# A change to a kernel

A Trainium2 kernel in Tile. Each change is traced through the code before it is run; then its result is given, and at the end why.

## The inputs

From the reference program:

~~~python
D_MODEL = 1024
BATCH = 1
SEQ = 256
DEPTH = 2
HEAD_DIM = 64
ROPE_THETA = 10000.0
A_Q_HEADS = 8
A_KV_HEADS = 2
A_WINDOW = 128
A_BLOCK = 128
B_Q_HEADS = 8
B_Q_RANK = 256
B_IDX_HEADS = 8
B_IDX_DIM = HEAD_DIM
B_TOPK_MAX = 256
B_QBLOCK = 128
C_HEADS = 16
C_BLOCK = 256
C_TOPK = 3
C_QCHUNK = 16
D_FF = 4 * D_MODEL
N_EVEN = (DEPTH + 1) // 2
N_ODD = DEPTH // 2
DN_ALPHA = (2 * DEPTH) ** 0.25
DN_BETA = (8 * DEPTH) ** -0.25
LN_EPS = 1e-5
RMS_EPS = 1e-6
AB_WIDTHS = (A_Q_HEADS * HEAD_DIM, A_KV_HEADS * HEAD_DIM, A_KV_HEADS * HEAD_DIM,
             B_Q_RANK, HEAD_DIM, HEAD_DIM, B_IDX_DIM, B_IDX_HEADS)
AB_IN_WIDTH = sum(AB_WIDTHS)
AB_MIX_WIDTH = (A_Q_HEADS + B_Q_HEADS) * HEAD_DIM
C_WIDTH = C_HEADS * HEAD_DIM
kernel_name = "hybrid_swa_dsa_moba_deepnorm_adaln"
_drawn_inputs = setup_inputs
def setup_inputs(seed: int = 0) -> dict:
    key = jax.random.key(seed)
    ks = jax.random.split(key, 20)
    f32 = jnp.float32
    n = lambda k, shp, s: jax.random.normal(k, shp, f32) * s
    D = D_MODEL
    return {
        "x": n(ks[0], (BATCH, SEQ, D), 1.0),
        "c": n(ks[1], (BATCH, D), 1.0),
        "positions": jnp.broadcast_to(jnp.arange(SEQ, dtype=jnp.int32)[None, :], (BATCH, SEQ)),
        "ab_w_in": n(ks[2], (N_EVEN, D, AB_IN_WIDTH), D ** -0.5),
        "ab_q_norm": 1.0 + n(ks[3], (N_EVEN, B_Q_RANK), 0.02),
        "ab_w_uq": n(ks[4], (N_EVEN, B_Q_RANK, B_Q_HEADS * HEAD_DIM), B_Q_RANK ** -0.5),
        "ab_w_uiq": n(ks[5], (N_EVEN, B_Q_RANK, B_IDX_HEADS * B_IDX_DIM), B_Q_RANK ** -0.5),
        "ab_sinks": n(ks[6], (N_EVEN, A_Q_HEADS), 1.0),
        "ab_w_out": n(ks[7], (N_EVEN, AB_MIX_WIDTH, D), AB_MIX_WIDTH ** -0.5 * DN_BETA),
        "c_w_in": n(ks[8], (N_ODD, D, 3 * C_WIDTH), D ** -0.5),
        "c_w_out": n(ks[9], (N_ODD, C_WIDTH, D), C_WIDTH ** -0.5 * DN_BETA),
        "ada_w": n(ks[10], (DEPTH, 2, D, 3 * D), 0.1 * D ** -0.5),
        "ada_b": n(ks[11], (DEPTH, 2, 3 * D), 0.02),
        "ln_g": 1.0 + n(ks[12], (DEPTH, 2, D), 0.02),
        "ln_b": n(ks[13], (DEPTH, 2, D), 0.02),
        "mlp_w1": n(ks[14], (DEPTH, D, D_FF), D ** -0.5),
        "mlp_w2": n(ks[15], (DEPTH, D_FF, D), D_FF ** -0.5 * DN_BETA),
    }
def setup_inputs(seed=0):
    import zlib
    import numpy as np
    out = dict(_drawn_inputs(seed))
    spreads = {}
    factors = {'ab_q_norm': 8.0, 'ab_sinks': 8.0}
    for name, (base, spread) in spreads.items():
        noise = np.random.default_rng([zlib.crc32(name.encode()), seed]).standard_normal(out[name].shape)
        drawn = base * np.exp(spread * noise) if base else spread * noise
        out[name] = __import__('jax').numpy.asarray(drawn.astype(out[name].dtype))
    for name, factor in factors.items():
        out[name] = (out[name] * factor).astype(out[name].dtype)
    return out
~~~

## The kernel

This version passes the check below. Parts that the changes do not touch are left out, as marked.

~~~python
import math
from contextlib import ExitStack, contextmanager
import numpy as np
import concourse.bass as bass
import concourse.mybir as mybir
import concourse.tile as tile
from concourse._compat import with_exitstack
from concourse.masks import make_identity
F32 = mybir.dt.float32
BF16 = mybir.dt.bfloat16
F32R = mybir.dt.float32r
I32 = mybir.dt.int32
AF = mybir.ActivationFunctionType
ALU = mybir.AluOpType
P = 128
D = 1024
KT = 8
NB = 2
HD = 64
ALPHA = 4 ** 0.25
LN_EPS = 1e-5
RMS_EPS = 1e-6
NEG = -1e38
SENT = -2e38
BIG = 3e38
NTOP = 64
IW_SCALE = 8 ** -0.5 * 64 ** -0.5
S_ADAB, S_LNG, S_LNB, S_QN, S_SINK, S_INV, S_C, S_END = 0, 96, 128, 160, 162, 170, 202, 210
NRAW = 4
NSPLIT = 6
SPLITS_LATER, ADA_LATER, ROWS_LATER = 200, 300, 0
LATER = {("ci", 0, 0): -1000, ("ci", 0, 1): -1000, ("w2", 0, 15, 0): -300, ("w2", 0, 15, 1): -300, ("co", 1, 1): -300, ("wo", 2, 0): 400, ("ada", 1, 6): 600, ("ada", 1, 7): 600, "cM1": 30, "cO011": -300, "cO100": 100, "wO000": 60, "wO100": 120, "wO101": 60, "wO110": -40, "wY10": -80}
BEHIND = {("w1", 0, 1, 0): "moments0", ("w1", 0, 1, 1): "norm0", ("w2", 0, 0, 0): "norm0",
          **{("ci", j, part): "norm" for j in (2, 3) for part in range(2)}}
X_STEPS = ({8: 4, 9: 4}, 13), ({i: 1 for i in range(3, 11)}, 12)
DIRECT = {("ada", 0, 8): "wh", ("ada", 0, 9): "wh", ("ada", 0, 10): "wl", ("ada", 0, 11): "wl", ("ada", 1, 0): "wh", ("ada", 1, 1): "wl"}
BESIDE = {"a0": [2, 2, 2, 2], "a1": [2, 2, 2, 2], "b0": [2, 2, 0, 0], "b1": [1, 1, 1, 1], "c10": [3, 1, 1, 1]}
def cw_parts(value, bits, count):
    parts, rest = [], value
    for _ in range(count):
        e = math.floor(math.log2(abs(rest)))
        q = 2.0 ** (e - bits + 1)
        c = math.floor(rest / q) * q
        parts.append(c)
        rest -= c
    return parts
@with_exitstack
def trunk(ctx: ExitStack, tc, c, x, pos, small, ln, ada, w_g, w_g1, w_uq, w_out, c_in, c_out, w1, w2, out):
    nc = tc.nc
    const = ctx.enter_context(tc.tile_pool(name="const", bufs=1))
    wp = ctx.enter_context(tc.tile_pool(name="wp", bufs=NRAW))
    sp = ctx.enter_context(tc.tile_pool(name="sp", bufs=NSPLIT))
    hp = ctx.enter_context(tc.tile_pool(name="hp", bufs=1))
    work = ctx.enter_context(tc.tile_pool(name="work", bufs=1))
    psum = ctx.enter_context(tc.tile_pool(name="psum", bufs=1, space=bass.MemoryType.PSUM))
    def pa(name):
        return psum.tile([P, 512], F32, name=name, tag="a", bufs=2)
    def pb(name):
        return psum.tile([P, 512], F32, name=name, tag="b", bufs=2)
    def pc(name):
        return psum.tile([P, 512], F32, name=name, tag="c", bufs=2)
    def pd(name):
        return psum.tile([P, 512], F32, name=name, tag="d", bufs=2)
    def col(shape, name, bufs=4, dtype=F32):
        return work.tile(shape, dtype, name=name, tag=name, bufs=bufs)
    def by_tensor(key):
        return key[0] == "ada" and (key[1] == 0 and key[2] >= 8 or key[1] == 1 and key[2] < 6)
    @contextmanager
    def later(n):
        if not n:
            yield
            return
        at = tc.cur_priority
        tc.cur_priority = at + n
        yield
        tc.cur_priority = at + (tc.cur_priority - at - n)
    def ada_ss(i):
        return [("ada", i, k) for k in range(8)]
    def ada_g(i):
        return [("ada", i, 8 + j) for j in range(4)]
    plan = [tuple(int(n) if n.isdigit() else n for n in key.split("_")) for key in (
        "g_0 g1_0 ada_0_2 ada_0_3 g_1 g1_1 ada_0_4 ada_0_5 g_2 g1_2 ada_0_6 ada_0_7 g_3 g1_3 "
        "uq ada_0_8 ada_0_9 ada_0_10 ada_0_11 ada_1_0 ada_1_1 wo_0 ada_1_2 wo_1 ada_1_3 ada_1_4 "
        "ada_1_5 wo_2 wo_3 ada_1_6 ada_1_7"
    ).split()]
    def mlp_plan(l, more, room):
        more, p = list(more), [("w1", l, 0)]
        for i in range(16):
            p += [("w1", l, j) for j in {13: (14, 15), 14: ()}.get(i, (i + 1,)) if j < 16] + [("w2", l, i)]
            take = room[i]
            p += more[:take]
            more = more[take:]
        assert not more
        return p
    plan += mlp_plan(0, ada_g(1) + ada_ss(2) + ada_g(2) + ada_ss(3)[:6], [0, 0] + 6 * [2] + 2 * [1] + 4 * [2] + [0, 0])
    plan += [("ci", j) for j in range(8)] + ada_ss(3)[6:7] + [("ci", 8), ("ci", 9)] + ada_ss(3)[7:] + [("ci", 10), ("ci", 11)]
    plan += [("co", j) for j in range(4)]
    plan += mlp_plan(1, ada_g(3), [0, 0] + 4 * [1] + 10 * [0])
    place = {key: i for i, key in enumerate(plan)}
    source = {"ada": lambda i, o: ada[i, o], "g": lambda k: w_g[k], "g1": lambda k: w_g1[k], "uq": lambda: w_uq,
              "wo": lambda j: w_out[j], "ci": lambda j: c_in[j], "co": lambda j: c_out[j],
              "w1": lambda l, i: w1[l, i], "w2": lambda l, i: w2[l, i]}
    firsts = []
    raw, parts, state = {}, {}, {"next": 0, "taken": 0, "half": 0, "critical": None, "rows": None, "copied": None, "columns": None}
    def direct():
        return sum(key[0] in ("g", "g1") or key in DIRECT for key in plan[state["taken"]:state["next"] + 1])
    def fill():
        while state["next"] < len(plan) and state["next"] < state["taken"] + NRAW + direct():
            key = plan[state["next"]]
            src = source[key[0]](*key[1:])
            if key[0] in ("g", "g1"):
                cuts, tag = ((0, 712, 1424), "wl") if key[0] == "g" else ((0, 1024), "wh")
                parts[key] = []
                for lo, hi in zip(cuts, cuts[1:]):
                    t = sp.tile([P, 1024], F32, name="w_" + key[0], tag=tag)[:, :hi - lo]
                    nc.sync.dma_start(t, src[:, lo:hi])
                    parts[key].append(t)
                state["next"] += 1
                if key == ("g1", 0):
                    load_early(1)
                continue
            if key in DIRECT:
                parts[key] = [sp.tile([P, 1024], F32, name="w_ada", tag=DIRECT[key]) for _ in range(2)]
                for j, t in enumerate(parts[key]):
                    nc.sync.dma_start(t, src[:, j * D:(j + 1) * D])
                state["next"] += 1
                continue
            t = wp.tile([P, 2048], F32, name="w_" + "_".join(map(str, key)), tag="w")
            if key[:2] == ("ada", 0) and key[2] < 8:
                for j in range(2):
                    nc.sync.dma_start(t[:, j * D:(j + 1) * D], src[:, j * D:(j + 1) * D])
            else:
                nc.sync.dma_start(t[:, :src.shape[1]], src)
            raw[key] = t
            state["next"] += 1
    def split(dh, dl, src, eng=nc.vector):
        state["cast"] = nc.scalar.copy(dh, src)
        return eng.tensor_sub(dl, src, dh.bitcast(F32))
    def take():
        key = plan[state["taken"]]
        w = raw.get(key)
        if key in DIRECT:
            ada_rows(key, parts[key])
        elif w is None:
            pass
        elif key[0] == "uq":
            parts[key] = [w[:, :1024], w[:, 1024:]]
        elif by_tensor(key):
            with later(ROWS_LATER):
                ada_rows(key, [w[:, :D], w[:, D:]])
        elif key[0] == "ada":
            j = state["half"]
            with later(LATER.get(key, ADA_LATER)):
                state["half"] = ada_product(key, j, w[:, j * D:(j + 1) * D])
            if state["half"]:
                return
        else:
            cuts = (0, 1024, 2048)
            parts[key] = []
            for part, (lo, hi) in enumerate(zip(cuts, cuts[1:])):
                if key in (("w1", 0, 0), ("w1", 1, 0), ("w2", 0, 15)):
                    wh, wl = (work.tile([P, 1024], F32R, name=n, tag="q4", bufs=5) for n in ("wh", "wl"))
                elif key in (("wo", 0), ("co", 0)):
                    if lo == 0:
                        wide = [t.rearrange("p k q -> p (k q)") for t in new_hT()]
                    wh, wl = wide[0][:, lo:hi], wide[1][:, lo:hi]
                elif key == ("ci", 0):
                    if lo == 0:
                        wh, wl = (work.tile([P, 1040], F32R, name=n, tag="vv", bufs=2)[:, :1024] for n in ("wh", "wl"))
                    else:
                        wh = sp.tile([P, 1024], F32R, name="wh", tag="wh")
                        wl = work.tile([P, 6, 256], F32R, name="wl", tag="keys").rearrange("p a k -> p (a k)")[:, :1024]
                else:
                    wh = sp.tile([P, 1024], F32R, name="wh", tag="wh")[:, :hi - lo]
                    wl = sp.tile([P, 1024], F32R, name="wl", tag="wl")[:, :hi - lo]
                half = (*key, part)
                with later(LATER.get(half, SPLITS_LATER)):
                    state["split"] = split(wh, wl, w[:, lo:hi], nc.gpsimd if key[0] == "wo" else nc.vector)
                    behind(BEHIND.get(half), state["split"])
                if key[0] == "wo":
                    behind("exp", state["cast"])
                if half == ("w2", 0, 15, 1):
                    state["early"] = state["cast"]
                if key in (("ci", 0), ("ci", 1)):
                    firsts.append((state["cast"], state["split"]))
                parts[key].append((wh, wl))
        state["taken"] += 1
        fill()
    def beside(count=1):
        while count > 0 and state["taken"] < len(plan):
            key = plan[state["taken"]]
            if key[0] != "ada" and key not in [("wo", j) for j in range(4)]:
                break
            count -= (key[0] == "ada") * (1 + by_tensor(key))
            take()
    def need(key):
        while place[key] >= state["taken"]:
            take()
        if by_tensor(key):
            ada_columns()
            ada_end()
        return parts.get(key)
    def ahead(count):
        while count and state["taken"] < len(plan):
            if plan[state["taken"]][0] != "ada":
                count -= 1
            take()
    def mm3(ps, a, b, start, stop):
        return [nc.tensor.matmul(ps, a[0], b[0], start=start, stop=False),
                nc.tensor.matmul(ps, a[0], b[1], start=False, stop=False),
                nc.tensor.matmul(ps, a[1], b[0], start=False, stop=stop)]
    crow = work.tile([1, 1040], F32, name="crow", tag="vv", bufs=2)[:, :D]
    nc.sync.dma_start(crow, c)
    sm = const.tile([P, S_END], F32, name="sm")
    nc.sync.dma_start(sm, small)
    posi = const.tile([P, NB], I32, name="posi")
    nc.sync.dma_start(posi, pos)
    early = {}
    def load_early(k):
        for j in range(2):
            early[k, j] = work.tile([P, D], F32, name="early", tag="q4", bufs=5)
            nc.sync.dma_start(early[k, j], ada[0, k, :, j * D:(j + 1) * D])
    xt = []
    for b in range(NB):
        t = const.tile([P, D], F32, name=f"x{b}")
# ... lines 226 to 229 left out
    ones = work.tile([1, 1040], F32, name="ones", tag="vv", bufs=2)[:, :P]
    nc.gpsimd.memset(ones, 1.0)
    cB = const.tile([P, D], F32, name="cB")
# ... lines 233 to 236 left out
    cT = const.tile([P, KT], F32, name="cT")
    nc.scalar.activation(cT, sm[:, S_C:S_C + KT], AF.Silu)
    ident = const.tile([P, P], F32, name="ident")
    make_identity(nc, ident)
    four = const.tile([P, 1], F32, name="four")
    nc.vector.tensor_reduce(out=four, in_=ident[:, ::32], op=ALU.add, axis=mybir.AxisListType.X)
    identb = const.tile([P, P], BF16, name="identb")
    nc.gpsimd.tensor_copy(identb, ident)
    mA = const.tile([P, 256], F32, name="mA")
    mC = const.tile([P, 256], F32, name="mC")
# ... lines 247 to 254 left out
    sel = const.tile([24, KT, P], BF16, name="sel")
# ... lines 256 to 259 left out
    mhalf = const.tile([P, 1], F32, name="mhalf")
    nc.gpsimd.memset(mhalf, -0.5)
    def rsqrt(dst, src):
        state["pow"] = nc.gpsimd.tensor_tensor(out=dst, in0=src, in1=mhalf, op=ALU.pow)
    nsink = const.tile([P, 8], F32, name="nsink")
    nc.gpsimd.tensor_scalar(nsink, sm[:, S_SINK:S_SINK + 8], -1.0, None, op0=ALU.mult)
    mods = [const.tile([P, 24], F32, name=f"mod{i}") for i in range(4)]
    facA = [const.tile([P, KT], F32, name=f"facA{i}") for i in range(4)]
    facB = [const.tile([P, KT], F32, name=f"facB{i}") for i in range(4)]
    def ada_bias(key, j):
        _, i, o = key
        ch = o + 8 * j if o < 8 else 2 * o + j
        return mods[i][:, ch:ch + 1], sm[:, S_ADAB + 24 * i + ch:S_ADAB + 24 * i + ch + 1]
    def ada_product(key, j, w):
        junk = work.tile([P, D], BF16, name="junk", tag="junk", bufs=1)
        m, bias = ada_bias(key, j)
        state[key, j] = nc.vector.tensor_tensor_reduce(out=junk, in0=w, in1=cB, scale=1.0, scalar=bias,
                                                       op0=ALU.mult, op1=ALU.add, accum_out=m)
        if key[0] == "ada" and key[1:] in ((1, 6), (1, 7)):
            lates.append(state[key, j])
        if j == 1:
            ada_factors(key)
        return 1 - j
    lates = []
    def behind(what, m):
        if what in state:
            tc.add_manual_dep(m.ins, state[what].ins.name, mybir.DependencyInfo(
                mybir.DependencyClass.NoSync, mybir.DependencyReason.DATA))
    def in_turn(m):
        behind("turn", m)
        state["turn"] = m
    def ada_rows(key, w):
        ada_columns()
        ps = pa("ps_ada")
        for k in range(KT):
            g = slice(32 * (k % 4), 32 * (k % 4 + 1))
            in_turn(nc.tensor.matmul(ps[g, :256], cT[:, k:k + 1].to_broadcast([P, 32]),
                                     w[k // 4][:, 256 * (k % 4):256 * (k % 4 + 1)], start=k < 4, stop=k >= 4))
        state["rows"] = key, ps
    def ada_copy():
        ada_end()
        if state["rows"] is None:
            return
        (key, ps), state["rows"] = state["rows"], None
        rows = work.tile([P, 512], F32, name="adarows", tag="r2", bufs=8)[:, :256]
        behind("exp", nc.scalar.copy(rows, ps[:, :256]))
        state["copied"] = key, ps, rows
    def ada_columns():
        ada_end()
        ada_copy()
        if state["copied"] is None:
            return
        (key, ps, rows), state["copied"] = state["copied"], None
        for j in range(2):
            in_turn(nc.tensor.matmul(ps[:, 256 + j:257 + j], rows[:, j * P:(j + 1) * P], four, start=True, stop=True))
        state["columns"] = key, ps
    def ada_end():
        if state["columns"] is None:
            return
        (key, ps), state["columns"] = state["columns"], None
        _, i, o = key
        a, z, step = (o, o + 9, 8) if o < 8 else (2 * o, 2 * o + 2, 1)
        behind("least", nc.vector.tensor_add(mods[i][:, a:z:step], ps[:, 256:258],
                                             sm[:, S_ADAB + 24 * i + a:S_ADAB + 24 * i + z:step]))
        ada_factors(key)
# ... lines 325 to 341 left out
    def row_bcast(cols, name):
# ... lines 343 to 351 left out
        rows = work.tile([24, P], BF16, name="bcrows", tag="bcrows", bufs=2)
        nc.scalar.copy(rows, ps[:24, :P])
        r = const.tile([P, D], F32, name=name, tag=name, bufs=1)
# ... lines 355 to 360 left out
    def gate_row(i):
        need(("ada", i, 11))
        gc = col([P, KT], "gcol", 2)
        nc.vector.tensor_scalar_add(gc, mods[i][:, 16:24], 1.0)
        return row_bcast(gc, "gateB")
    def ln_rows(i):
        t = [const.tile([P, D], F32, name=n, tag=n, bufs=1) for n in ("lngB", "lnbB")]
        for j in range(2):
            nc.sync.dma_start(t[j], ln[j, i:i + 1].to_broadcast([P, D]))
        return t
    def new_hT():
        return [hp.tile([P, KT, 256], F32R, name=n, tag=n) for n in ("hTh", "hTl")]
    def modulate(src, b, i, hT):
        for h in range(2):
# ... lines 375 to 378 left out
            t = work.tile([P, 4, P], F32, name="h32", tag="r2", bufs=8)
# ... lines 380 to 389 left out
    def project(ps, hT, b, pieces, n=512):
        per = KT // 4
        for k in range(KT):
            wh, wl = need(pieces[k // 4])[k // per % 2]
            s = slice((k % per) * n, (k % per + 1) * n)
            q = slice(b * P, (b + 1) * P)
            mm3(ps[:, :n], (hT[0][:, k, q], hT[1][:, k, q]), (wh[:, s], wl[:, s]), k == 0, k == KT - 1)
    def rope(src, heads, b, dsts, eng=nc.vector):
        t1 = work.tile([P, 8, HD], F32, name="rope1", tag="r2", bufs=8)[:, :heads]
        t2 = work.tile([P, 8, HD], F32, name="rope2", tag="r2", bufs=8)[:, :heads]
        cs = cosT[:, b:b + 1, :].to_broadcast([P, heads, HD])
        lo = sinT[:, b:b + 1, :32].to_broadcast([P, heads, 32])
        hi = sinT[:, b:b + 1, 32:].to_broadcast([P, heads, 32])
        eng.tensor_mul(t1, src, cs)
        eng.tensor_mul(t2[:, :, :32], src[:, :, 32:], lo)
        eng.tensor_mul(t2[:, :, 32:], src[:, :, :32], hi)
        for d, view in dsts:
            state["vector"] = eng.tensor_add(d, view(t1), view(t2))
    plain = lambda t: t
    def evac(ps, n=512):
        t = work.tile([P, 512], F32, name="evac", tag="r2", bufs=8)
        nc.scalar.copy(t[:, :n], ps[:, :n])
        return t
    def heads_of(t):
        return t.rearrange("p (h d) -> p h d", d=HD)
    def to_T(srcs, dst):
        ps = pc("ps_T")
        for j, s in enumerate(srcs):
            nc.tensor.transpose(ps[:, j * P:(j + 1) * P], s, ident)
        for d, rows in dst:
            nc.scalar.copy(d[rows], ps[rows, :len(srcs) * P].rearrange("p (n q) -> p n q", q=P))
    def attend(b, qT, kT, vv, mask, y, apart, sinks, side=""):
# ... lines 422 to 426 left out
        for p0 in (0, 2):
            pv = pd("ps_pv")
            for half in range(2):
                ada_copy()
                pipe.append(half_step(b, p0, half, qT, kT, vv, mask, y, heads, head, sinks, negm, pv))
                advance()
                count = next(room)
                beside(count) if count else ada_columns()
                yield
    pipe = []
    def advance():
        for s in pipe[::-1]:
            if next(s, pipe) is pipe:
                pipe.remove(s)
    def drain():
        while pipe:
            advance()
    def half_step(b, p0, half, qT, kT, vv, mask, y, heads, head, sinks, negm, pv):
        nk = P * (b + 1)
        ps = pb("ps_s")
        pr = work.tile([P, 2, 256], F32, name="prob", tag="prob", bufs=3)
# ... lines 448 to 463 left out
        flat = work.tile([P, 512], F32, name="probT", tag="probT", bufs=2)[:, :2 * nk]
# ... lines 465 to 486 left out
        nc.vector.tensor_mul(yv, pv[:, :, :, :64], den.to_broadcast([P, 2, 2, HD]))
    def together(*gens):
        gens = list(gens)
        while gens:
            for g in list(gens):
                if next(g, gens) is gens:
                    gens.remove(g)
    def y_half(y, yT, h):
        ps = pc("ps_yT")
        for j in range(4):
            nc.tensor.transpose(ps[:, j * P:(j + 1) * P], y[:, (4 * h + j) * P:(4 * h + j + 1) * P], ident)
        t = evac(ps)
        split(yT[0][:, 4 * h:4 * h + 4], yT[1][:, 4 * h:4 * h + 4], t.rearrange("p (n q) -> p n q", q=P))
    def new_yT(b):
        hi = work.tile([P, KT, P], F32R, name="yTh", tag="q4", bufs=5)
        if b == 0:
            return hi, work.tile([P, KT, P], F32R, name="yTl", tag="q4", bufs=5)
        lo = work.tile([P, 1040], F32R, name="yTl", tag="vv", bufs=2)[:, :D]
        return hi, lo.rearrange("p (n q) -> p n q", n=KT)
    def out_part(ps, yT, key, kq, start, stop):
        halves = need(key)
        for k in range(4):
            wh, wl = halves[k // 2]
            s = slice((k % 2) * 512, (k % 2 + 1) * 512)
            kt = 4 * kq + k
            mm3(ps, (yT[0][:, kt], yT[1][:, kt]), (wh[:, s], wl[:, s]), start and k == 0, stop and k == 3)
    def new_z():
        return work.tile([P, D], F32, name="z", tag="w4", bufs=2), col([P, 2, 6], "stats")
    def residual(b, h, ps, gB, zst):
        z, st = zst
        s = slice(h * 512, (h + 1) * 512)
        m = nc.vector.tensor_mul(z[:, s], ps, gB[:, s])
        nc.vector.scalar_tensor_tensor(z[:, s], in0=xt[b][:, s], scalar=ALPHA, in1=z[:, s], op0=ALU.mult, op1=ALU.add)
        return m, nc.vector.bn_stats(st[:, h], z[:, s])
    def moments(st):
        mv = col([P, 2], "mv")
        nc.vector.bn_aggr(mv, st.rearrange("p a s -> p (a s)"))
        rs = col([P, 1], "rs")
        state["moments"] = nc.vector.tensor_scalar_add(rs, mv[:, 1:2], LN_EPS)
        rsqrt(rs, rs)
        return mv, rs
    def norm(b, zst):
        z, st = zst
        mv, rs = moments(st)
        state["moments%d" % b] = state["moments"]
        for h in range(2):
            s = slice(h * 512, (h + 1) * 512)
            m = nc.vector.tensor_scalar(z[:, s], z[:, s], mv[:, 0:1], rs, op0=ALU.subtract, op1=ALU.mult)
            state["norm"] = state["norm%d" % b] = m
    def new_x(zs, gb):
        for b in range(NB):
            for h in range(2):
                s = slice(h * 512, (h + 1) * 512)
                behind("vector", nc.vector.tensor_mul(xt[b][:, s], zs[b][0][:, s], gb[0][:, s]))
                yield
                behind("vector", nc.vector.tensor_add(xt[b][:, s], xt[b][:, s], gb[1][:, s]))
                yield
    def renew(finish, gb, i):
        need(("ada", i, 7))
        zs = [new_z() for b in range(NB)]
        hT = new_hT()
# ... lines 548 to 561 left out
    xT = [work.tile([P, 4, 256], F32, name=f"xT{h}", tag="w4", bufs=2) for h in range(2)]
# ... lines 563 to 567 left out
    def group(ps, b, k, hk, s):
        w = need(("g", k // 2))[k % 2]
        nc.tensor.matmul(ps[b][:, :s.stop - s.start], hk[:, b * P:(b + 1) * P], w[:, s], start=k == 0, stop=k == KT - 1)
    for k in range(KT):
        if k < 2:
            for j in range(2):
                ada_product(("ada", 0, k), j, early[k, j])
        else:
            need(("ada", 0, k))
        if k == 0:
            h32 = hp.tile([P, KT, 256], F32, name="h32", tag="hTh")
# ... lines 579 to 590 left out
    posf = const.tile([P, NB], F32, name="posf")
    m = nc.vector.tensor_copy(posf, posi)
    tc.add_manual_dep(m.ins, state[("ada", 0, 1), 1].ins.name, mybir.DependencyInfo(
        mybir.DependencyClass.NoSync, mybir.DependencyReason.DATA))
    ang = const.tile([P, NB, 32], F32, name="ang")
    for b in range(NB):
        nc.vector.tensor_scalar_mul(ang[:, b], sm[:, S_INV:S_INV + 32], posf[:, b:b + 1])
    kk = const.tile([P, NB, 32], F32, name="kk")
# ... lines 599 to 605 left out
    cosT = const.tile([P, NB, HD], F32, name="cosT")
    sinT = const.tile([P, NB, HD], F32, name="sinT")
# ... lines 608 to 614 left out
    warm = const.tile([P, 1], F32, name="warm")
    nc.scalar.activation(warm, cosT[:, 0, :1], AF.Exp)
    acc, g0 = g0, work.tile([P, 1040], F32, name="g0", tag="vv", bufs=2)
# ... lines 618 to 622 left out
    pair = work.tile([P, 4, 256], F32, name="pair", tag="pair")
    mB, cqT = pair[:, :2], pair[:, 2:]
    keys = work.tile([P, 6, 256], F32, name="keys", tag="keys")
# ... lines 626 to 629 left out
    iw = work.tile([P, NB, 8], F32, name="iw")
    vB = work.tile([P, NB, 65], F32, name="vB")
    vA = work.tile([P, NB, 2, 65], F32, name="vA")
    nc.gpsimd.memset(vB[:, :, 64:], 1.0)
    nc.gpsimd.memset(vA[:, :, :, 64:], 1.0)
    for b in range(NB):
        t = g0[b]
        sq = work.tile([P, D], BF16, name="junk", tag="junk", bufs=1)
        ss = col([P, 1], "ss")
        nc.vector.tensor_tensor_reduce(out=sq[:, :256], in0=t[:, :256], in1=t[:, :256], scale=1.0, scalar=0.0,
                                       op0=ALU.mult, op1=ALU.add, accum_out=ss)
        nc.vector.tensor_scalar(ss, ss, 1.0 / 256, RMS_EPS, op0=ALU.mult, op1=ALU.add)
        rsqrt(ss, ss)
        cqn = work.tile([P, 256], F32, name="cqn", tag="prob2", bufs=2)
        nc.vector.tensor_scalar_mul(cqn, t[:, :256], ss)
        ps = pc("ps_cq")
        for j in range(2):
            nc.tensor.transpose(ps[:, j * P:(j + 1) * P], cqn[:, j * P:(j + 1) * P], ident)
        for j in range(2):
            nc.scalar.activation(cqT[:, j, b * P:(b + 1) * P], ps[:, j * P:(j + 1) * P], AF.Copy,
                                 scale=sm[:, S_QN + j:S_QN + j + 1])
    for b in range(NB):
        t = g0[b]
        q = slice(b * P, (b + 1) * P)
        kd = work.tile([P, 4, 2, HD], F32, name="kd", tag="r2", bufs=8)[:, :2]
        rope(t[:, 256:512].rearrange("p (a t d) -> p a t d", a=2, t=2)[:, :, 0, :], 2, b,
             [(kd[:, :, 0], plain), (kd[:, :, 1], plain)])
        ps = pc("ps_kd")
        for j in range(2):
            nc.tensor.transpose(ps[:, j * P:(j + 1) * P], kd[:, j].rearrange("p a d -> p (a d)"), ident)
        for half in range(2):
            rows = slice(half * HD, (half + 1) * HD)
            nc.scalar.copy(ikT[half][rows, q], ps[rows, P:2 * P])
        for half in range(2):
            rows = slice(half * HD, (half + 1) * HD)
            nc.scalar.copy(bkT[half][rows, q], ps[rows, :P])
        nc.gpsimd.tensor_copy(vB[:, b, :64], t[:, 320:384])
        nc.vector.tensor_scalar_mul(iw[:, b], t[:, 448:456], IW_SCALE)
    def q4(name):
        return work.tile([P, 4, 256], F32, name=name, tag="q4", bufs=5)
    def to_qT(qf, dst, b):
        n = P // len(dst)
        to_T([qf[:, j * P:(j + 1) * P] for j in range(4)],
             [(d[:, :, b * P:(b + 1) * P], slice(i * n, (i + 1) * n)) for i, d in enumerate(dst)])
    iqT, aqT = q4("iqT"), q4("aqT")
    bqT = work.tile([P, 1040], F32, name="bqT", tag="vv", bufs=2)[:, :1024].rearrange("p (n q) -> p n q", n=4)
    hf = lambda t: t.rearrange("p (h q) d -> p h q d", h=2)
    def b_queries(which, b):
        ps = pa("ps_uq")
        q = slice(b * P, (b + 1) * P)
        for k in range(2):
            w = need(("uq",))[k]
            nc.tensor.matmul(ps, cqT[:, k, q], w[:, which * 512:which * 512 + 512], start=k == 0, stop=k == 1)
        return ps
    def b_rope(ps, dst, b):
        qr = work.tile([P, 8, HD], F32, name="qr", tag="r2", bufs=8)
        rope(heads_of(ps), 8, b, [(qr, plain)])
        to_qT(qr.rearrange("p h d -> p (h d)"), dst, b)
    def a_rope(ps, b):
        qr = work.tile([P, 4, 2, HD], F32, name="qr", tag="r2", bufs=8)
        rope(heads_of(ps), 8, b, [(qr.rearrange("p q h d -> p h q d"), hf)])
        to_qT(qr.rearrange("p q h d -> p (q h d)"), [aqT], b)
    def a_krope(t, b):
        kr = work.tile([P, 8, HD], F32, name="kr", tag="r2", bufs=8)
        rope(heads_of(t[:, :P]), 2, b, [(kr[:, :2], plain)])
        nc.vector.tensor_copy(vA[:, b, :, :64], heads_of(t[:, P:256]))
        ps = pc("ps_T")
        nc.tensor.transpose(ps[:, :P], kr[:, :2].rearrange("p h d -> p (h d)"), ident)
        for half in range(2):
            rows = slice(half * HD, (half + 1) * HD)
            nc.scalar.copy(akT[half][rows, b * P:(b + 1) * P], ps[rows, :P])
    def index(b):
        nk = P * (b + 1)
        m = mC[:, P:] if b == 0 else mC
        sc = work.tile([P, 256], F32, name="score", tag="prob2", bufs=2)
        first = True
        for p0 in (0, 2):
            for half in range(2):
                ps = pb("ps_i")
                rl = work.tile([P, 2, 256], F32, name="rl", tag="prob", bufs=3)
                for j in range(2):
                    nc.tensor.matmul(ps[:, j * 256:j * 256 + nk], iqT[:, p0 + j, b * P:(b + 1) * P],
                                     ikT[half][:, :nk], start=True, stop=True)
                nc.scalar.activation(rl[:, :, :nk], ps.rearrange("p (j k) -> p j k", j=2)[:, :, :nk], AF.Relu)
                for j in range(2):
                    hd = 2 * (p0 + j) + half
                    nc.vector.scalar_tensor_tensor(sc[:, :nk], in0=rl[:, j, :nk], scalar=iw[:, b, hd:hd + 1],
                                                   in1=(m if first else sc[:, :nk]), op0=ALU.mult, op1=ALU.add)
                    first = False
        return sc
    def select(b, sc):
        nk = P * (b + 1)
        m = mC[:, P:] if b == 0 else mC
        for r in range(NTOP // 8):
            mx = col([P, 8], "mx")
            nc.vector.max(out=mx, in_=sc[:, :nk])
            nc.vector.match_replace(out=sc[:, :nk], in_to_replace=mx, in_values=sc[:, :nk], imm_value=SENT)
            if r % 2 and r < NTOP // 8 - 1:
                yield
        nc.vector.scalar_tensor_tensor(mB[:, b, :nk], in0=m, scalar=SENT, in1=sc[:, :nk], op0=ALU.add, op1=ALU.subtract)
    ys = [work.tile([P, D], F32, name=f"y{b}", tag="w4", bufs=2) for b in range(NB)]
    def a_prep(b):
        a_krope(ak[b], b)
        a_rope(aq[b], b)
    def a_side(b):
        yield from attend(b, aqT, lambda p, half: akT[half], lambda kb, hd: vA[:, kb, hd // 4], mA[:, P:] if b == 0 else mA,
                          ys[b][:, :512], True, True, "a%d" % b)
    def b_side(b):
        yield from attend(b, bqT, lambda p, half: bkT[half], lambda kb, hd: vB[:, kb], mB[:, b, :P * (b + 1)], ys[b][:, 512:],
                          False, False, "b%d" % b)
    scores = [None, None]
    def index_keys(b):
        scores[b] = index(b)
    def steps(*todo):
        for f, *args in todo:
            with later(LATER.get(names[f] + str(args[0]), 0)):
                f(*args)
            yield
    def iq(b):
        b_rope(b_queries(1, b), [iqT], b)
    def bq(b):
        b_rope(b_queries(0, b), [bqT], b)
    a_prep(0)
    iq(0)
    iq(1)
    with later(40):
        for b in range(NB):
            bq(b)
    picks = {}
    def pick(b):
        if b not in picks:
            picks[b] = select(b, scores[b])
        next(picks[b], None)
    todo = {"i": index_keys, "q": bq, "s": pick, "a": a_prep, "k": iq}
    names = {f: n for n, f in todo.items()}
    st = ["a0", "i0 a1 i1 s0", "a1", "s0 s0 s0 s1", "b0", "b1"]
    side = lambda n: (a_side if n[0] == "a" else b_side)(int(n[1]))
    ops = lambda t: steps(*[(todo[n[0]], int(n[1])) for n in t.split()])
    together(side(st[0]), ops(st[1]))
    together(side(st[2]), ops(st[3]))
    def mixed_out(ys, name, i, first, second, under_first, under_second, after):
        yT, accs, zs, got = [None, None], {}, {}, {}
        got["ln"] = ln_rows(i)
        def step(s):
            op, *n = s
            b = int(n[0]) if n else 0
            if op in todo:
                with later(LATER.get(s, 0)):
                    todo[op](b)
            if op == "Y":
                if n[1] == "0":
                    yT[b] = new_yT(b)
                with later(LATER.get(name[0] + s, 0)):
                    y_half(ys[b], yT[b], int(n[1]))
                if n[1] == "1":
                    zs[b] = new_z()
            elif op == "O":
                h, kq = int(n[1]), int(n[2])
                if (b, h) not in accs:
                    accs[b, h] = pa("ps_out")
                need((name, 2 * h + kq))
                with later(LATER.get(name[0] + s, 0)):
                    out_part(accs[b, h], yT[b], (name, 2 * h + kq), kq, kq == 0, kq == 1)
            elif op == "G":
                with later(LATER.get(name[0] + s, 0)):
                    got["gate"] = gate_row(i)
            elif op == "R":
                with later(LATER.get(name[0] + s, 0)):
                    residual(b, int(n[1]), accs[b, int(n[1])], got["gate"], zs[b])
            elif op == "N":
                with later(LATER.get(name[0] + s, 0)):
                    norm(b, zs[b])
            elif op == "M":
                if b == 0:
                    need(("ada", i + 1, 7))
                    got["h"] = new_hT()
                with later(LATER.get(name[0] + s, -100)):
                    modulate(zs[b][0], b, i + 1, got["h"])
        def go(todo):
            for group in todo.split("|"):
                for s in group.split():
                    step(s)
                yield
        together(first, go(under_first))
        together(second, go(under_second))
        while lates:
            behind("least", lates.pop())
        drain()
        together(go(after))
        def rest():
            step("M1")
            return new_x([zs[0], zs[1]], got["ln"])
        return got["h"], rest
    hT, rest = mixed_out(ys, "wo", 0, side(st[4]), side(st[5]),
                         "s1 Y00 | s1 | s1 O000 Y10 | O100",
                         "G | | Y01 O001 R00",
                         "O010 O011 R01 N0 Y11 | M0 O101 | O110 R10 | O111 R11 | N1")
    def mlp(l, hT, rest, rows):
        held = l == 0
        steps, at = X_STEPS[l]
        acc = [[(pd if b else pa)("ps_m2") for h in range(2)] for b in range(NB)]
        us = {}
        def first(i):
            halves = need(("w1", l, i))
            ps = pb("ps_m1")
            for f in range(2):
                for k in range(KT):
                    wh, wl = halves[k // 4]
                    s = slice((k % 4) * 256 + f * P, (k % 4) * 256 + (f + 1) * P)
                    mm3(ps[:, f * 256:(f + 1) * 256], (wh[:, s], wl[:, s]), (hT[0][:, k], hT[1][:, k]), k == 0, k == KT - 1)
            r = work.tile([P, 512], F32, name="relu", tag="r2", bufs=8)
            uh = work.tile([P, 512], F32R, name="uh", tag="r2", bufs=8)
            ul = work.tile([P, 512], F32R, name="ul", tag="r2", bufs=8)
            m = nc.scalar.activation(r, ps, AF.Relu)
            if held and i == 15:
                behind("early", m)
            nc.scalar.activation(r, r, AF.Square)
            state["vector"] = split(uh, ul, r)
            us[i] = uh, ul
        def first_tokens(i, b):
            halves = need(("w1", l, i))
            q = slice(b * P, (b + 1) * P)
            ps = pb("ps_m1")[:, :256]
            for k in range(KT):
                wh, wl = halves[k // 4]
                s = slice((k % 4) * 256, (k % 4 + 1) * 256)
                mm3(ps, (hT[0][:, k, q], hT[1][:, k, q]), (wh[:, s], wl[:, s]), k == 0, k == KT - 1)
            r = work.tile([P, 512], F32, name="relu", tag="r2", bufs=8)
            if b == 0:
                us[i] = [work.tile([P, 512], F32R, name=n, tag="r2", bufs=8) for n in ("uh", "ul")]
            nc.scalar.activation(r[:, :256], ps, AF.Relu)
            pt = pc("ps_u")
            for f in range(2):
                nc.tensor.transpose(pt[:, f * P:(f + 1) * P], r[:, f * P:(f + 1) * P], ident)
            nc.scalar.activation(r[:, 256:], pt[:, :256], AF.Square)
            split(*(u.rearrange("p (f t) -> p f t", f=2)[:, :, q] for u in us[i]),
                  r[:, 256:].rearrange("p (f t) -> p f t", f=2))
        def second(i, b, h):
            halves = need(("w2", l, i))
            for f in range(2):
                s = slice(f * 256 + b * P, f * 256 + (b + 1) * P)
                wh, wl = halves[f]
                o = slice(h * 512, (h + 1) * 512)
                for m in mm3(acc[b][h], (us[i][0][:, s], us[i][1][:, s]), (wh[:, o], wl[:, o]),
                             i == 0 and f == 0, i == 15 and f == 1):
                    if i > 13 or b and i == 13:
                        behind("last", m)
                        state["last"] = m
        need(("w1", l, 1))
        for i in range(2):
            first_tokens(i, 0)
        more = rest()
        for i in range(2):
            first_tokens(i, 1)
        for i in range(16):
            if i >= 1:
                need(("w2", l, i - 1))
            if held and i == 15:
                need(("w2", l, i))
                ahead(2)
            if i > 1:
                first(i)
            if held and i == 15:
                for cast, low in firsts:
                    behind("cast", cast)
                behind("vector", firsts[0][1])
            if i == at:
                gB, gb = rows()
            for _ in range(steps.get(i, 0)):
                next(more)
            if i < 15:
                need(("w1", l, i + 1))
            if 1 <= i < 15:
                for b in range(NB):
                    for h in range(2):
                        if not (b and i == 14):
                            second(i - 1, b, h)
        need(("w2", l, 15))
        def finish(b, zst):
            for i in range(14 - b, 15) if held or not b else ():
                for h in range(2):
                    second(i, b, h)
            for h in range(2):
                for i in range(13, 16) if b and not held else (15,):
                    second(i, b, h)
                m, done = residual(b, h, acc[b][h], gB, zst)
                behind("firsts" if held and b else None if held else "done", m)
                state["done"] = done
        return finish, gb
    finish, gb = mlp(0, hT, rest, lambda: (gate_row(1), ln_rows(1)))
    hT, more = renew(finish, gb, 2)
    ys = [work.tile([P, D], F32, name=f"y{b}", tag="w4", bufs=2) for b in range(NB)]
    def c_project(g, got):
        qT = q4("cqT_")
        kT = [q4("ckT_"), work.tile([P, 4 + 2 * g, 256], F32, name="ckT_", tag=("pair", "keys")[g])[:, :4]]
        for half in range(2):
            nc.gpsimd.memset(kT[half][(1 - half) * HD:(2 - half) * HD], 0.0)
        vv = work.tile([P, 1040], F32, name="vv", tag="vv", bufs=2)
        vv = vv.rearrange("p (b h e) -> p b h e", b=NB, h=8)
        got += [qT, kT, vv]
        nc.gpsimd.memset(vv[:, :, :, 64:], 1.0)
        def products(part, b):
            ps = (pd if g == 0 and b else pa)("ps_c")
            project(ps, hT, b, [("ci", 6 * g + 2 * part), ("ci", 6 * g + 2 * part + 1)])
            if part == 2:
                nc.scalar.copy(vv[:, b, :, :64], heads_of(ps))
            else:
                b_rope(ps, ([qT], kT)[part], b)
        for part, b in ([(0, 0), (1, 0), (0, 1), (1, 1)] if g == 0 else [(0, 0), (0, 1), (1, 0), (1, 1)]) + [(2, 0), (2, 1)]:
            products(part, b)
            if b == 1:
                ahead(1)
            if g == 0 and (part, b) != (0, 0):
                for _ in range(2):
                    next(more, None)
            yield
    def c_attend(g, got, blocks=range(NB)):
        qT, kT, vv = got
        for b in blocks:
            yield from attend(b, qT, lambda p, half: kT[half][:, p], lambda kb, hd: vv[:, kb, hd], mC[:, P:] if b == 0 else mC,
                              ys[b][:, g * 512:(g + 1) * 512], False, False, "c%d%d" % (g, b))
    got = [[], []]
    together(c_project(0, got[0]))
    together(c_attend(0, got[0]), c_project(1, got[1]))
    hT, rest = mixed_out(ys, "co", 2, c_attend(1, got[1], [0]), c_attend(1, got[1], [1]),
                         "| | Y00 | | O000 | | Y10",
                         "G | O100 | Y01 O001 R00 | O010 | O011 R01 | N0",
                         "Y11 O101 O110 R10 O111 R11 N1 M0")
    finish, gb = mlp(1, hT, rest, lambda: (gate_row(3), ln_rows(3)))
    zs = [new_z() for b in range(NB)]
    for b in range(NB):
        finish(b, zs[b])
        z = zs[b][0]
        mv, rs = moments(zs[b][1])
        for s in (slice(0, 512), slice(512, D)):
            nc.vector.scalar_tensor_tensor(z[:, s], in0=z[:, s], scalar=mv[:, 0:1], in1=gb[0][:, s],
                                           op0=ALU.subtract, op1=ALU.mult)
        cuts = (0, 512, 768, D) if b else (0, 512, D)
        for q, lo, hi in zip((nc.sync, nc.scalar, nc.sync), cuts, cuts[1:]):
            nc.vector.scalar_tensor_tensor(xt[b][:, lo:hi], in0=z[:, lo:hi], scalar=rs, in1=gb[1][:, lo:hi],
                                           op0=ALU.mult, op1=ALU.add)
            q.dma_start(out[b * P:(b + 1) * P, lo:hi], xt[b][:, lo:hi])
def _ktiles(w, cols):
    k = w.shape[0] // P
    return w[:, cols].reshape(k, P, -1).transpose(1, 0, 2).reshape(P, -1)
def _layout(a):
    arrs = {}
    arrs["c"] = a["c"]
    arrs["x"] = a["x"][0]
    arrs["pos"] = a["positions"][0].reshape(NB, P).T
    lane = lambda v: v.reshape(-1, P).T
    small = [lane(a["ada_b"].reshape(-1)), lane(a["ln_g"].reshape(-1)), lane(a["ln_b"].reshape(-1)),
             lane(a["ab_q_norm"][0]), np.broadcast_to(a["ab_sinks"], (P, 8)),
             np.broadcast_to((10000.0 ** (-np.arange(0, HD, 2, dtype=np.float32) / np.float32(HD))).astype(np.float32)[None], (P, 32)),
             lane(a["c"].reshape(-1))]
    arrs["ln"] = np.stack([a["ln_g"].reshape(4, D), a["ln_b"].reshape(4, D)])
    arrs["small"] = np.concatenate(small, axis=1)
    aw = a["ada_w"].reshape(4, D, 3 * D).transpose(0, 2, 1)
    pairs = [c for k in range(8) for c in (k, 8 + k)] + list(range(16, 24))
    arrs["ada"] = aw.reshape(4, 24, P, D)[:, pairs].reshape(4, 12, 2, P, D).transpose(0, 1, 3, 2, 4).reshape(4, 12, P, 2 * D)
    for i, o in [(0, o) for o in range(8, 12)] + [(1, o) for o in range(6)]:
        m = a["ada_w"].reshape(4, D, 24, P)[i][:, pairs[2 * o:2 * o + 2]].reshape(D, 2 * P)
        arrs["ada"][i, o] = _ktiles(m, slice(None))
    w = a["ab_w_in"][0]
    halves = lambda m: np.stack([m[:, :m.shape[1] // 2], m[:, m.shape[1] // 2:]])
    arrs["w_g"] = np.concatenate([w[:, 768:], w[:, 512:768]], axis=1).reshape(4, 2, P, 712).transpose(0, 2, 1, 3).reshape(4, P, -1)
    arrs["w_g1"] = _ktiles(w, slice(0, 512)).reshape(P, 4, 1024).transpose(1, 0, 2)
    arrs["w_uq"] = _ktiles(np.concatenate([a["ab_w_uq"][0], a["ab_w_uiq"][0]], axis=1), slice(None))
    proj = lambda m, n: np.concatenate([halves(_ktiles(m, slice(s, s + 512))) for s in n])
    arrs["w_out"] = proj(a["ab_w_out"][0], (0, 512))
    arrs["c_in"] = proj(a["c_w_in"][0], (0, 1024, 2048, 512, 1536, 2560))
    arrs["c_out"] = proj(a["c_w_out"][0], (0, 512))
    arrs["w1"] = np.stack([np.stack([_ktiles(m, slice(256 * i, 256 * i + 256)) for i in range(16)]) for m in a["mlp_w1"]])
    arrs["w2"] = a["mlp_w2"].reshape(2, 16, 2, P, D).transpose(0, 1, 3, 2, 4).reshape(2, 16, P, 2 * D)
    return {k: np.ascontiguousarray(v) for k, v in arrs.items()}
def kernel(**inputs):
    import concourse.bacc as bacc
    from concourse.bass_utils import run_bass_kernel_spmd as run
    arrs = _layout({k: np.asarray(v) for k, v in inputs.items()})
    nc = bacc.Bacc("TRN2", target_bir_lowering=False, num_devices=1)
    args = {k: nc.dram_tensor(f"in_{k}_dram", v.shape, mybir.dt.from_np(v.dtype), kind="ExternalInput").ap()
            for k, v in arrs.items()}
    o = nc.dram_tensor("out_0_dram", (NB * P, D), F32, kind="ExternalOutput").ap()
    with tile.TileContext(nc) as tc:
        trunk(tc, out=o, **args)
    r = run(nc, [{f"in_{k}_dram": v for k, v in arrs.items()}], core_ids=[0])
    return r.results[0]["out_0_dram"].reshape(1, NB * P, D)
~~~

## The check

Each version is built for the chip and then run in the instruction-level simulator with its race detector on. The run must end, and the outputs must be finite and agree with the reference within bounds. A version can fail by a data race, a semaphore race, a deadlock, NaN or inf, wrong values, a read of memory that it has not written, or a refusal by the build. The simulator fills memory that was never written with NaN and refuses most reads of bytes that still belong to an earlier tile. Tile gives a tile its slot at its first write; tiles of one tag take their slots in the order in which the code first writes them, while other ready work may be reordered; a deadlock over slots is found when the kernel is built. The race detector takes semaphore waits and drains, with what follows from them, as order. Queue order serves between TensorE's matmuls and transposes, except in the row-tile case below; on another engine it does not order a compute instruction's write after an earlier compute instruction's read, whatever the distance. It also counts as data races, when nothing orders them, two engines on one PSUM bank and 32-partition quadrant, reads included; two matmuls from different row tiles of one tiling mode into one bank and quadrant; and two Pool instructions in which different Q7 cores both read or both write the same 16 partitions, the cores being counted from each operand's start partition. A wait on an engine's compute instruction covers its earlier compute instructions. Most reads of SBUF or PSUM bytes last written under another tensor's name are refused, padding included.

## Change 1, to the kernel above

~~~diff
--- before.py
+++ after.py
@@ -1,5 +1,6 @@
 import math
 from contextlib import ExitStack, contextmanager
+from itertools import islice
 import numpy as np
 import concourse.bass as bass
 import concourse.mybir as mybir
@@ -29,7 +30,7 @@
 NRAW = 4
 NSPLIT = 6
 SPLITS_LATER, ADA_LATER, ROWS_LATER = 200, 300, 0
-LATER = {("ci", 0, 0): -1000, ("ci", 0, 1): -1000, ("w2", 0, 15, 0): -300, ("w2", 0, 15, 1): -300, ("co", 1, 1): -300, ("wo", 2, 0): 400, ("ada", 1, 6): 600, ("ada", 1, 7): 600, "cM1": 30, "cO011": -300, "cO100": 100, "wO000": 60, "wO100": 120, "wO101": 60, "wO110": -40, "wY10": -80}
+LATER = {("ci", 0, 0): -1000, ("ci", 0, 1): -1000, ("w2", 0, 15, 0): -300, ("w2", 0, 15, 1): -300, ("co", 1, 1): -300, ("wo", 2, 0): 400, ("ada", 1, 6): 600, ("ada", 1, 7): 600, "cM1": 30, "cV": 150, "cO011": -300, "cO100": 100, "wO000": 60, "wO100": 120, "wO101": 60, "wO110": -40, "wY10": -80}
 BEHIND = {("w1", 0, 1, 0): "moments0", ("w1", 0, 1, 1): "norm0", ("w2", 0, 0, 0): "norm0",
           **{("ci", j, part): "norm" for j in (2, 3) for part in range(2)}}
 X_STEPS = ({8: 4, 9: 4}, 13), ({i: 1 for i in range(3, 11)}, 12)
@@ -790,6 +791,9 @@
                 need((name, 2 * h + kq))
                 with later(LATER.get(name[0] + s, 0)):
                     out_part(accs[b, h], yT[b], (name, 2 * h + kq), kq, kq == 0, kq == 1)
+            elif op == "V":
+                with later(LATER[name[0] + s]):
+                    next(second)
             elif op == "G":
                 with later(LATER.get(name[0] + s, 0)):
                     got["gate"] = gate_row(i)
@@ -950,9 +954,10 @@
                               ys[b][:, g * 512:(g + 1) * 512], False, False, "c%d%d" % (g, b))
     got = [[], []]
     together(c_project(0, got[0]))
-    together(c_attend(0, got[0]), c_project(1, got[1]))
+    second = c_project(1, got[1])
+    together(c_attend(0, got[0]), islice(second, 5))
     hT, rest = mixed_out(ys, "co", 2, c_attend(1, got[1], [0]), c_attend(1, got[1], [1]),
-                         "| | Y00 | | O000 | | Y10",
+                         "V | | Y00 | | O000 | | Y10",
                          "G | O100 | Y01 O001 R00 | O010 | O011 R01 | N0",
                          "Y11 O101 O110 R10 O111 R11 N1 M0")
     finish, gb = mlp(1, hT, rest, lambda: (gate_row(3), ln_rows(3)))
~~~

### Trace

1. Hunks in order.
 - Import: `islice` is added.
 - `LATER`: a key `"cV": 150` is added, a priority shift only.
 - `step` in `mixed_out`: a branch `op == "V"` runs `next(second)`.
 - Call site: `second = c_project(1, got[1])`, with only `islice(second, 5)` run beside `c_attend(0, ...)`. This touches tile `vv` (tag "vv", 2 bufs), a tag "a" PSUM bank and the weights ("ci", 10) and ("ci", 11).
 - The step string `under_first` now starts with `V`.

2. Trips of `c_project(1)`. For g == 1 the list is (0,0), (0,1), (1,0), (1,1), (2,0), (2,1), with one `yield` after each. `islice(second, 5)` draws five items and stops, so (2,0) has run and (2,1) has not. `together` then finds the islice exhausted and removes it, while the generator stays suspended after (2,0). The sixth product therefore depends entirely on `V`.

3. Which generator does `next(second)` advance? `step` is nested in `def mixed_out(ys, name, i, first, second, under_first, under_second, after)`. That parameter shadows the `second` of `trunk`. In the "co" call the argument is `c_attend(1, got[1], [1])`. So `V` advances the attention of block 1 by one trip, and nothing else holds a live path to `c_project(1)`. Product (2,1) is never emitted.

4. Does Python or the bookkeeping raise first? `step("V")` gives op "V", n empty, b = 0. "V" is not in the `todo` dict, and `LATER["cV"]` exists. The generator is not executing at that moment: `together(first, go(under_first))` runs only `first` and `go`. By then `got[1]` holds three entries, so `qT, kT, vv = got` unpacks. The first `next` yields normally after a half step, so no StopIteration arises. The "wo" call contains no V.

5. Does the early half step deadlock on slots? Half steps are now b0, b1, b0, b0, b0, then three of b1. PSUM tag "d" has two slots. Block 0's first `pv` takes one and block 1's `pv` the other, held until its second half. Block 0's second `pv` waits only for block 0's first, whose halves are both issued before it. Block 1's second `pv` comes after those. No cycle shows in the printed lines; `attend` and `half_step` are partly left out.

6. Weights. (2,0) already calls `need` for ("ci", 10) and ("ci", 11) through `project`, since 6 + 4 = 10 and 11. The lost `ahead(1)` would only have taken ("co", 0) early; `need((name, 2 * h + kq))` in O000 takes it instead. `new_hT()` for ("co", 0) follows the last printed read of `hT` by (2,0). The take order is unchanged, and nothing stalls.

7. Who writes the bytes of group 1's `vv`? Its shape is [P, 2, 8, 65], 520 elements per block.
 - `nc.gpsimd.memset(vv[:, :, :, 64:], 1.0)` writes the 65th column of each head in both blocks.
 - (2,0) writes `vv[:, 0, :, :64]`.
 - `vv[:, 1, :, :64]` was to come from `nc.scalar.copy(vv[:, b, :, :64], heads_of(ps))` at b = 1, which is gone. Eight runs of 64 elements per partition remain unwritten in this tile.

8. Are they read? Block 1's attention is given `lambda kb, hd: vv[:, kb, hd]`, and `nk = P * (b + 1)` = 256, two key blocks. `pr` and `flat` are sized for both, and the causal mask `mC` for b = 1 covers 256 keys. The value product over kb = 1 must therefore read `vv[:, 1, hd]`. The exact matmul line is left out, yet the accessor and `nk` leave no other source for those keys.

9. What lies in those bytes? The "vv" slots held earlier tiles: `wh`/`wl` of ("ci", 0, 0), before those `bqT` and `yTl`. Group 0's `vv` stays live through `c_attend(0)`, so group 1's memset takes the other slot. Elements 520 and up there were last written under another tensor's name. Stale data is thus refused at the read, before any finite wrong value reaches an output. An ordering race is not the issue, as no writer exists at all.

10. Other places: Y00 and Y10 read group 0's columns of `ys`, and the pipe advances at least as often before each as it did. Y01 still comes after three advances of the second phase. No fault is found there.

11. Weighing: the shadowed name removes the only writer of block 1's values on every schedule, while no earlier deadlock or build refusal follows from the printed lines. The forecast is a refused read of bytes of `vv[:, 1]` that still hold an earlier tile's data.

Verdict before the run: it reads memory that it has not written, or goes out of bounds (chance of passing: 2 in 100).

### Result

The version read memory that it had not written, or went out of bounds.

~~~text
RuntimeError: Attempt to read data for sbuf tensor vv_3656 (id: 644) accessed memory that's potentially conflicting with
  - wh_3152 (line 170, id: 569)
~~~

## Trying a fix

Step 3 found the shadowed `second`; steps 7 to 9 explain the message: `vv_3656` is group 1's `vv`, read where `wh_3152` last wrote. `V` must resume `c_project(1)`. Renaming the outer variable does so and leaves both `mixed_out` calls unchanged.

~~~diff
--- before.py
+++ after.py
@@ -794,5 +794,5 @@
             elif op == "V":
                 with later(LATER[name[0] + s]):
-                    next(second)
+                    next(c_rest)
             elif op == "G":
                 with later(LATER.get(name[0] + s, 0)):
@@ -955,6 +955,6 @@
     got = [[], []]
     together(c_project(0, got[0]))
-    second = c_project(1, got[1])
-    together(c_attend(0, got[0]), islice(second, 5))
+    c_rest = c_project(1, got[1])
+    together(c_attend(0, got[0]), islice(c_rest, 5))
     hT, rest = mixed_out(ys, "co", 2, c_attend(1, got[1], [0]), c_attend(1, got[1], [1]),
                          "V | | Y00 | | O000 | | Y10",
~~~

`V` now emits product (2,1), which writes `vv[:, 1, :, :64]` before any block 1 attention is emitted. Block 0 reads only key block 0. `beside` stops at ("co", 0), so `ahead(1)` takes it, after product (2,1) has read `hT` and the last weights in code order. The remaining risk is a slot cycle through left-out attention lines or the 150 priority shift. The tag "a" bank is free of open sums there, so a pass is likely. Chance of passing: 90 in 100.

The patched version passed the check.

The run confirms that, once `V` resumes `c_project(1)`, the refused read is gone and no slot deadlock or race appears; the patched version was not run on a chip. It cures the fault: product (2, 1) is emitted again, ahead of block 1's attention. It adds no wait of its own and gives up no part of the change. Renaming the `second` parameter of `mixed_out` would serve equally.

## Why change 1 failed

The rule comes from the check's text: most reads of SBUF or PSUM bytes last written under another tensor's name are refused. Before the change, `together` ran all six trips of `c_project(1)`, so no lookup of a name decided whether a writer was emitted.

A chip would be harmed (not run): by the code, stale weight parts would stand in for nearly all of block 1's values; `wh` wrote only the first 1024 elements of its slot, so elements 1024 to 1038 would hold older bytes.

The trace in hindsight. The forecast was right. Step 3 decided it, with steps 7 and 8 naming the missing writer and its reader. One detail of step 9 is false: "Elements 520 and up there were last written under another tensor's name". The memset had written eight of them, 584 to 1039 in steps of 65, under `vv`'s own name. The message settles what step 9 left open between `wh` and `wl`: the conflict is with `wh`. Step 8 inferred the matmul from the accessor and `nk`, since that line is left out. Step 5 also rested partly on left-out lines of `attend` and `half_step`; the failing run's reaching a simulated read supports its finding of no slot deadlock. The patched version passed with the 150 shift and the five-trip `islice` in place, so neither was at fault.

To carry over. When a generator is suspended with `islice` and resumed by name inside a nested function, check which binding that name resolves to there, parameters included, and then count that every tile write in its remaining trips is still emitted before the first read.
